# A change to a kernel

A Trainium2 kernel in raw Bass. Each change is traced through the code before it is run; then its result is given, and at the end why.

## The inputs

From the reference program:

~~~python
D_MODEL = 1024
BATCH = 1
SEQ = 512
DEPTH = 2
PLE_DIM = 256
ROPE_THETA = 500000.0
MAX_POS_OFFSET = 4096
A_HEAD_DIM = 64
A_HEADS = D_MODEL // (2 * A_HEAD_DIM)
A_ROT = A_HEAD_DIM // 4
A_PATTERNS = ((128, 1), (512, 4), (2048, 16))
B_HEADS = D_MODEL // 128
B_Q_LORA = 3 * D_MODEL // 8
B_KV_LORA = D_MODEL // 4
B_NOPE = 64
B_ROPE = 32
B_V = 64
C_HEAD_DIM = 64
C_HEADS = D_MODEL // (2 * C_HEAD_DIM)
C_ROT = C_HEAD_DIM // 4
D_FF = 256 * math.ceil(8 * D_MODEL / 3 / 256)
CONV_WIDTH = 3
Q_BLOCK = 128
LN_EPS = 1e-5
RMS_EPS = 1e-6
NEG_INF = -1e30
N_AB = (DEPTH + 1) // 2
N_C = DEPTH // 2
ALPHA = (2 * DEPTH) ** 0.25
BETA = (8 * DEPTH) ** -0.25
A_WIDTH = A_HEADS * A_HEAD_DIM
AB_IN = 3 * A_WIDTH + B_Q_LORA + B_KV_LORA + B_ROPE
AB_MIX = A_WIDTH + B_HEADS * B_V
C_QK = C_HEADS * 2 * C_HEAD_DIM
C_MIX = C_HEADS * 2 * C_HEAD_DIM
N_BRANCH = 4
BRANCH_WIDTH = D_MODEL // N_BRANCH
HEAD_DIM = 64
NSA_HEADS = BRANCH_WIDTH // HEAD_DIM
NSA_CMP_LEN = 32
def setup_inputs(seed=0):
    out = dict(first_inputs(seed))
    for name, value in second_inputs(seed + 1).items():
        if name != "x":
            out[name + "_2"] = value
    return out
def setup_inputs(seed=0):
    import zlib
    import numpy as np
    out = dict(_drawn_inputs(seed))
    spreads = {}
    factors = {'ab_q_norm': 8.0,
     'ab_kv_norm': 8.0,
     'c_subln': 8.0,
     'ffn_conv_b': 7.645,
     'cmp_pos_2': 5.358,
     'cmp_b1_2': 21.996,
     'cmp_b2_2': 8.0}
    for name, (base, spread) in spreads.items():
        noise = np.random.default_rng([zlib.crc32(name.encode()), seed]).standard_normal(out[name].shape)
        drawn = base * np.exp(spread * noise) if base else spread * noise
        out[name] = __import__('jax').numpy.asarray(drawn.astype(out[name].dtype))
    for name, factor in factors.items():
        out[name] = (out[name] * factor).astype(out[name].dtype)
    return out
~~~

## The kernel

This version passes the check below. Parts that the changes do not touch are left out, as marked.

~~~python
import math
from contextlib import ExitStack
import numpy as np
import concourse.bass as bass
from concourse import mybir
F32 = mybir.dt.float32
F32R = mybir.dt.float32r
BF16 = mybir.dt.bfloat16
I32 = mybir.dt.int32
ALU = mybir.AluOpType
ACT = mybir.ActivationFunctionType
AX_X = mybir.AxisListType.X
P = 128
S = 512
D = 1024
KD = D // P
ST = S // P
DEPTH = 2
HD = 64
# ... lines 20 to 51 left out
    for layer in range(DEPTH):
# ... lines 53 to 60 left out
    for layer in range(DEPTH):
# ... lines 62 to 205 left out
        for lo in range(0, P, width):
# ... lines 207 to 232 left out
    for lo in range(0, P, B_ROPE):
# ... lines 234 to 245 left out
    for lo in (0, HD):
# ... lines 247 to 290 left out
    for layer in range(DEPTH):
# ... lines 292 to 304 left out
    for layer in range(DEPTH):
# ... lines 306 to 320 left out
def build(nc, dram, out):
    ctx = ExitStack()
    with ctx:
        def sb(name, shape, dt=F32):
            return ctx.enter_context(nc.sbuf_tensor(name, shape, dt))
        def sem(name):
            return ctx.enter_context(nc.semaphore(name))
# ... lines 328 to 370 left out
        def parts(name, kb, *shape, base=region_at):
            size = 4 * int(np.prod(shape))
            return [nc.alloc_sbuf_tensor_at(f"{name}_{part}", [P, *shape], F32R, offset=base + int(1024 * kb) + i * size)
                    for i, part in enumerate(("hi", "lo"))]
        def parts_at(name, kbs, *shape):
            return [nc.alloc_sbuf_tensor_at(f"{name}_{part}", [P, *shape], F32R, offset=region_at + 1024 * kb)
                    for kb, part in zip(kbs, ("hi", "lo"))]
# ... lines 378 to 388 left out
        moving = parts("moving", 0, KD, S)
# ... lines 390 to 405 left out
        log_count = place(108, ST, S)
        cos_a, sin_a = rope_a[:, 0, :], rope_a[:, 1, :]
        cos_b, sin_b = place(116, S), place(118, S)
        qk_c = place(64, 16, S)
        v_c = place(96, ST, KD * P)
        square = place(64, KD, S)
        hid_kb = 2 * KF
        hid = parts("hid", 32, KF, S)
        conv_t = place(32 + 2 * hid_kb, 2, S)
        gelu_t = place(36 + 2 * hid_kb, 2, S)
        z_ffn = place(16, KD, S)
        square_sum, late_sum, drift, drift_sq = (place(120 + 2 * j, S) for j in range(4))
        square_late = place(0, 4, S)
        gained = parts("gained", 80, KD, S)
        p_in_t = place(40 + 2 * hid_kb, 2, S)
        p_parts = parts("p", 0, 2, S, base=prob_at)
        rope_parts = parts("rope", 4, 2, S, base=prob_at)
        sig_p = place(96, KD, S)
        kcvc = prob[:, 0, :]
        blocks_x = prob[:, 1:3, :].rearrange("p t (l n) -> p (t l) n", n=CMP_N)
        blocks = nc.alloc_sbuf_tensor_at("blocks", [P, CMP_LEN, 2, 2, CMP_N], F32R, offset=region_at + 32 * 1024)
        hid_sum = place(116.5, 2, 2 * CMP_N)
        pool_u, pool_a, pool_b = (place(32 + i * 2 * (PAD + S) / KB, 2, PAD + S) for i in range(3))
        nq = place(64, 2, S)
        ksw = place(68, 2, S)
        fqk = place(72, 4, S)
        v_s = place(80, ST, HD)
        v_w = place(81, ST, HD)
        v_f = place(82, ST, 4 * HD)
        decay_k, decay_q0 = parts("decay", 92, S)
        decay_q1 = nc.alloc_sbuf_tensor_at("decay_q1", [P, S], F32R, offset=region_at + 1024 * 96)
        cmp_p = place(98, S)
        cmp_pt = place(100, S)
        gate_sig = place(121, S)
        vc_bd = place(110, 2, P)
        hid_k = place(111, CMP_N)
        hid_v = place(111.125, 4, CMP_N)
        kc = place(111.625, CMP_N)
        gate_col = place(111.75, ST, 12)
        conv_u = place(112, 2, 2 + S)
        v_t = place(117, S)
        conv_x, conv_b = prob[:, 0:2, :], rstd
        sg = place(64, KD, S)
        sg_raw = [place(kb, S) for kb in (86, 88, 90, 102, 104, 106, 117, 119)]
        branch = parts("branch", 80, KD, S)
        sig_m = place(32, 2, N_BRANCH, S)
        acc = parts_at("acc", (48, 64), KD, S)
        full = [sem(f"slot{i}_full") for i in range(RING)]
        split_hi, split_ready = sem("split_hi"), sem("split_ready")
        hi_ready, parts_ready = sem("hi_ready"), sem("parts_ready")
        x_in = [sem(f"x_in{i}") for i in range(KD // 2)]
        hid_hi, hid_parts = sem("hid_hi"), sem("hid_parts")
        later_in, late_in, unit_set = sem("later_in"), sem("late_in"), sem("unit_set")
        half_done, block_done = sem("half_done"), sem("block_done")
        inputs_in = sem("inputs_in")
        setup_dve, setup_act = sem("setup_dve"), sem("setup_act")
        link_dve, link_act = sem("link_dve"), sem("link_act")
        v_stored = sem("v_stored")
        rope_raw, rope_split, rope_perm, roped = sem("rope_raw"), sem("rope_split"), sem("rope_perm"), sem("roped")
        rope_freed, rope_sined = sem("rope_freed"), sem("rope_sined")
        lat_raw, qb_stored, kb_stored = sem("lat_raw"), sem("qb_stored"), sem("kb_stored")
        squared, summed, std_ready, normed = sem("squared"), sem("summed"), sem("std_ready"), sem("normed")
        scored, maxed, exped, scaled = sem("scored"), sem("maxed"), sem("exped"), sem("scaled")
        turned, pt_stored, weighed, attended = sem("turned"), sem("pt_stored"), sem("weighed"), sem("attended")
        z_ready, mean_ready, centered = sem("z_ready"), sem("mean_ready"), sem("centered")
# ... lines 471 to 476 stand in the diff
        conv_mid2 = sem("conv_mid2")
        p_loaded, ple_sig, ple_term, x_ple = sem("p_loaded"), sem("ple_sig"), sem("ple_term"), sem("x_ple")
        kpe_spread = sem("kpe_spread")
        inverted, p0_scaled = sem("inverted"), sem("p0_scaled")
        c_inverse, c_spread = sem("c_inverse"), sem("c_spread")
        constants_bf = sem("constants_bf")
        stored, prepared, spread = sem("stored"), sem("prepared"), sem("spread")
        compress_step, cleared, gated = sem("compress_step"), sem("cleared"), sem("gated")
        sig_ready, merged, merge_link, x_next = sem("sig_ready"), sem("merged"), sem("merge_link"), sem("x_next")
        out_stored = sem("out_stored")
        T = {}
        T["v"] = Tally([("A", i) for i in range(4)] + [("B", i) for i in range(4)] + [("C", i) for i in range(8)])
        T["squared"], T["summed"], T["std"], T["normed"] = Tally(), Tally(), Tally(), Tally()
        for n in range(5):
            T["squared"].add(("lat", n))
        for j in range(2):
            T["summed"].add(("lat", j)), T["std"].add(("lat", j))
        for n in range(5):
            T["normed"].add(("lat", n))
        def plan_ln(i):
            for n in range(KD):
                T["squared"].add(("ln", i, n)), T["normed"].add(("ln", i, n))
            T["summed"].add(("ln", i)), T["std"].add(("ln", i))
            for n in range(1, KD if i % 2 else KD - 1):
                T["square_added"].add((i, n))
            for n in range(direct(i)):
                T["shifted"].add((i, n))
            for n in range(direct(i), KD):
                T["prescaled"].add((i, n))
        def direct(i):
            return 4 if i % 2 else 5
        T["square_added"], T["shifted"], T["prescaled"] = Tally(), Tally(), Tally()
        plan_ln(0), plan_ln(1)
        for n in range(C_HEADS):
            T["squared"].add(("C", n)), T["normed"].add(("C", n))
        for g in range(2):
            T["summed"].add(("C", g)), T["std"].add(("C", g))
        plan_ln(2), plan_ln(3)
        for i in range(DEPTH + 1):
            for n in range(KD):
                T["squared"].add(("rms", i, n)), T["normed"].add(("rms", i, n))
            T["summed"].add(("rms", i)), T["std"].add(("rms", i))
        T["parts"] = Tally([("x", 0, n) for n in range(KD)] + [("lat", n) for n in range(5)])
        for layer in range(DEPTH):
            keys = [("mix", layer, n) for n in range(KD)] + [("ln", 2 * layer, n) for n in range(KD)]
            keys += [("p", layer)] + [("ln", 2 * layer + 1, n) for n in range(KD)]
            keys += [("x", 1, n) for n in range(KD if layer == 0 else 0)]
            for key in keys:
                T["parts"].add(key)
        for layer in range(DEPTH):
            for key in [*[("gained", layer, n) for n in range(KD)], *[("h2", layer, n) for n in range(KD)], ("blocks", layer)]:
                T["parts"].add(key)
            for t in GATE_ORDER:
                T["parts"].add(("branch", layer, t))
        T["stored"], T["prepared"] = Tally(), Tally()
        for layer in range(DEPTH):
            for key in ["gsig", "fl", "ln", "gcol", "vs", "vw", "fq0", "fq1", "fk0", "fk1", "hidk", "hidv", "pool0", "pool1", "cmp_exp", "fv0", "fv1",
                        "fv2", "fv3", "cx0", "cx1", "cb0", "cb1",
                        "pm0", "pm1", "pm2", "pm3", *[f"sr{t}" for t in range(8)], *[f"sg{t}" for t in GATE_ORDER]]:
                T["stored"].add((key, layer))
            for key in ["kcvc", "small", "kskw", "vsvw", "blocks", "hid", "vc", "decay", "cmp_shift", "cmp_p", "cmp_pt", "pooled",
                        "cu0", "cu1", "convy0", "convy1"]:
                T["prepared"].add((key, layer))
        first_c = TURN_AT[("C", 0), 0]
        def blend_slot(t, c):
# ... lines 542 to 549 left out
        def both(parts, at):
            return parts[0][at], parts[1][at]
# ... lines 552 to 573 left out
        def _(pe):
# ... lines 575 to 585 left out
            def project(key, bank, rhs, ready=None, halfway=None):
                w = arrived(key)
                for k in range(KD):
# ... lines 589 to 593 left out
                    if ready:
                        pe.wait_ge(parts_ready, T["parts"][ready + (k,)])
# ... lines 596 to 599 left out
            def project_pair(first, two_banks, ready):
# ... lines 601 to 603 left out
                for k in range(KD):
# ... lines 605 to 607 left out
                    pe.wait_ge(parts_ready, T["parts"][ready + (k,)])
# ... lines 609 to 638 left out
            def tokens_values(keys, lhs, banks, width, per, ready=None):
                for i, key in enumerate(keys):
                    w = arrived(key)
                    if ready:
                        pe.wait_ge(parts_ready, T["parts"][ready + (i * per + per - 1,)])
# ... lines 644 to 750 left out
            def residual_norm(i):
# ... lines 752 to 763 left out
                if i % 2 == 0:
                    pe.wait_ge(squared, T["squared"][("ln", i, KD - 1)])
# ... lines 766 to 780 left out
            def feed_forward(i):
# ... lines 782 to 784 left out
                project_pair(n0, (psum[0][:], psum[2][:]), ("ln", i - 1))
# ... lines 786 to 837 left out
            def per_layer(layer):
                for n in range(KD):
                    if n == 0:
                        pe.wait_ge(parts_ready, T["parts"][("p", layer)])
# ... lines 842 to 844 left out
                        project_pair(AT[("plegate", layer, 0)], (psum[0][:], psum[1][:]), ("ln", 2 * layer + 1))
# ... lines 846 to 883 left out
            def mixer_b():
                pe.wait_ge(parts_ready, T["parts"][("lat", 4)])
# ... lines 886 to 973 left out
            def compress(layer, i):
                if i == 0:
                    pe.wait_ge(parts_ready, T["parts"][("blocks", layer)])
# ... lines 977 to 1107 left out
            def merge(layer):
                n0 = AT[("merge", layer, 0, 0)]
                per = N_BRANCH + 1
                with pe.Fori(0, KD // 4) as it:
                    for d in range(4):
# ... lines 1113 to 1126 left out
                        pe.wait_ge(parts_ready, T["parts"][("branch", layer, GATE_ORDER[-1])])
# ... lines 1128 to 1172 left out
        def _(act):
            linked = [0]
            def link(ins):
                linked[0] += 1
                ins.then_inc(link_act, 1)
                act.wait_ge(link_act, linked[0])
            def raw(job, dst, src, scale=1.0, bias=None):
                if bias is None:
                    ins = act.activation(dst, src, ACT.Copy, scale=scale)
                else:
                    ins = act.activation(dst, src, ACT.Identity, bias=bias, scale=scale)
                ins.then_inc(rope_raw, 1)
# ... lines 1185 to 1250 left out
                        finish(units[n // ST - 2])
                act.activation(table_in[:, 1:2], col("eps_ln"), ACT.Sqrt)
                for at in turns[-3:]:
                    copy_turned(*at)
                for u in units[-2:]:
                    finish(u)
            def load_p(layer):
                act.dma_start(p_in_t, dram["p_t"][:, layer * 2 * S:layer * 2 * S + 2 * S].rearrange(
                    "p (t s) -> p t s", t=2)).then_inc(p_loaded, 16)
            def setup():
                for i in range(KD // 2):
                    act.dma_start(x[:, 2 * i:2 * i + 2, :], dram["x_t"][:, 2 * i * S:2 * i * S + 2 * S].rearrange(
                        "p (t s) -> p t s", t=2)).then_inc(x_in[i], 16)
                for n in range(KD):
                    act.wait_ge(x_in[n // 2], 16)
                    upper(("x", 0, n), moving[0][:, n, :], x[:, n, :])
                lo = TABS["log_count"]
                act.dma_start(log_count, dram["tables"][:, lo:lo + ST * S].rearrange("p (q k) -> p q k", q=ST)).then_inc(
                    later_in, 16)
                act.dma_start(small_w[:, :], dram["small_w"]).then_inc(later_in, 16)
                act.dma_start(cmp_pos[:, :], dram["cmp_pos"]).then_inc(later_in, 16)
                act.dma_start(b2v[:, :], dram["b2v"]).then_inc(later_in, 16)
                load_p(0)
                act.nop().then_inc(sig_ready, N_BRANCH)
                act.wait_ge(setup_dve, SETUP["rest"])
                act.activation(sin_a, rest[:, 0, :], ACT.Sin)
                act.activation(sin_b, rest[:, 1, :], ACT.Sin)
                act.activation(angle[:, :, :], rest[:, :, :], ACT.Sin, scale=0.5).then_inc(setup_act, 1)
                act.wait_ge(setup_dve, SETUP["lam_sums"])
                act.activation(neg_lam[:, 2:4], neg_lam[:, 0:2], ACT.Exp).then_inc(setup_act, 1)
            def mixer_a():
                values(range(4), ("vA", 3), lambda i: v_ab[:, i, :], lambda i: psum[i])
                act.wait_ge(constants_bf, 3)
                for n in range(5):
                    act.wait_ge(block_done, done(("lat", n)))
                    act.activation(lat[:, n, :], psum[n % 4][:], ACT.Copy).then_inc(lat_raw, 1)
                    act.wait_ge(lat_raw, n + 1)
                    act.activation(lat_square[:, n, :], lat[:, n, :], ACT.Square).then_inc(squared, 1)
                act.wait_ge(block_done, done(("kpe", 0)))
                raw_upper(("kpe",), psum[1][0:B_QK, :])
                for t in range(8):
                    act.wait_ge(block_done, done(("qkA", t)))
                    raw_upper(("qkA", t), psum[t % 4][:], HD ** -0.5 if t < 4 else 1.0)
                    if t == 0:
                        deviation(("lat", 0), psum[6], Q_LORA, col("eps_rms"), 0)
                        deviation(("lat", 1), psum[7], KV_LORA, col("eps_rms"), 1)
            def mixer_b():
                act.wait_ge(block_done, done(("qup", 0)))
                for r in range(2):
                    raw_upper(("qB", r), psum[r][:], B_QK ** -0.5)
                for h in range(B_HEADS):
                    act.wait_ge(block_done, done(("qup", 1 + h // 4)))
                    bank = psum[2 + h // 2 if h < 4 else 4 + h // 2]
                    act.activation(q_b[0:B_NOPE, h, :], bank[HD * (h % 2):HD * (h % 2) + HD, :], ACT.Copy,
                                   scale=B_QK ** -0.5).then_inc(qb_stored, 1)
                act.wait_ge(block_done, done(("kvk", 0)))
                for h in range(B_HEADS):
                    act.activation(k_b[0:B_NOPE, h, :], psum[h // 2][HD * (h % 2):HD * (h % 2) + HD, :],
                                   ACT.Copy).then_inc(kb_stored, 1)
                values(range(4), ("kvv", 0), lambda i: v_ab[:, i, :], lambda i: psum[4 + i])
            def split_mix(layer, last, tiles):
                act.wait_ge(block_done, done(last))
                for n in tiles:
                    act.wait_ge(normed, T["normed"][("C", n)])
                    upper(("mix", layer, n), moving[0][:, n, :], mix[:, n, :])
# ... lines 1316 to 1321 stand in the diff
                src = z_ffn if i % 2 else z
                scaled_ahead(i)
                through_bank = range(1, 4 if i % 2 else KD - 1)
                for n in range(KD):
                    if n < direct(i):
                        act.wait_ge(shifted, T["shifted"][(i, n)])
                    else:
                        act.wait_ge(z_ready, KD * i + n + 1)
                    if n == 0:
                        dst = square_sum
                    elif n in through_bank:
                        if n >= 3:
                            act.wait_ge(square_added, T["square_added"][(i, n - 2)])
                        dst = psum[4 + n % 2][:]
                    else:
                        dst = square_late[:, n - 4, :]
                    act.activation(dst, src[:, n, :], ACT.Square).then_inc(squared, 1)
                act.wait_ge(mean_ready, i + 1)
                act.activation(drift, psum[5][:], ACT.Copy, scale=1.0 / D).then_inc(drift_ready, 1)
                act.wait_ge(drift_ready, i + 1)
                act.activation(drift_sq, drift, ACT.Square).then_inc(drift_squared, 1)
                act.wait_ge(variance, i + 1)
                act.activation(std[:, 0, :], std[:, 1, :], ACT.Sqrt, bias=col("eps_ln")).then_inc(std_ready, 1)
                name = ("ln_mix_b", "ln_ffn_b")[i % 2]
                for n in range(KD):
                    act.wait_ge(normed, T["normed"][("ln", i, n)])
                    act.activation(moving[0][:, n, :], scaled_bank(i, n), ACT.Identity,
                                   bias=col(name, KD * (i // 2) + n)).then_inc(hi_ready, 1)
            def feed_forward(i):
                layer = i // 2
                n0 = AT[("gate", layer, 0)]
                act.wait_ge(p_loaded, 16 * (layer + 1))
                upper(("p", layer), p_parts[0][:, :, :], p_in_t)
                with act.Fori(0, KF // 2) as it:
                    for par in range(2):
                        w1 = COLS["conv_w"] + layer * 3 * KF + KF + par
                        b = COLS["conv_b"] + layer * KF + par
                        act.wait_ge(block_done, 4 * it + (n0 + 2 * par + 1))
                        act.activation(conv_t[:, par, :], psum[par][:], ACT.Identity,
                                       scale=cols[:, bass.ds(2 * it + w1, 1)],
                                       bias=cols[:, bass.ds(2 * it + b, 1)]).then_inc(conv_mid, 1)
                        act.wait_ge(conv_done, 2 * it + (par + 1 + KF * layer))
                        act.activation(gelu_t[:, par, :], conv_t[:, par, :], ACT.Gelu_apprx_tanh).then_inc(gelu_done, 1)
                        act.wait_ge(hid_ready, 2 * it + (par + 3 + KF * layer))
                        act.activation(hid[0][:, 2 * it + par, :], gelu_t[:, par, :], ACT.Copy).then_inc(hid_hi, 1)
            def per_layer(layer):
                for n in range(KD):
                    act.wait_ge(block_done, done(("plegate", layer, n)))
                    act.activation(sig_p[:, n, :], psum[n % 4][:], ACT.Sigmoid).then_inc(ple_sig, 1)
                    if layer and n:
                        gain(0, n - 1)
                if layer:
                    gain(0, KD - 1)
                if layer == 0:
                    act.wait_ge(parts_ready, T["parts"][("p", 0)])
                    load_p(1)
                    for n in range(KD):
                        act.wait_ge(x_ple, n + 1)
                        upper(("x", 1, n), moving[0][:, n, :], x[:, n, :])
                else:
                    act.wait_ge(parts_ready, T["parts"][("p", 1)])
                    act.dma_start(late, dram["tables"][:, TABS["cos2"]:NTABS]).then_inc(late_in, 16)
            def heads_ab(kind):
                if kind == "A":
                    act.activation(table_in[:, 0:1], col("eps_ln"), ACT.Exp)
# ... lines 1387 to 1419 left out
            def project_second(layer):
# ... lines 1421 to 1432 left out
                for c in range(2):
                    rows = slice(HD * c, HD * c + HD)
                    ins = act.activation(blocks[rows, :, 0, c, :], blocks_x[rows], ACT.Copy)
                ins.then_inc(hi_ready, 1)
# ... lines 1437 to 1510 left out
        def _(dve):
            linked = [0]
            def link(ins):
                linked[0] += 1
                ins.then_inc(link_dve, 1)
                dve.wait_ge(link_dve, linked[0])
            def rope_first(job, bank, tile, cos, scale=1.0):
                g, rows = ROPE_AT[job], tile.shape[0]
                hi, lo = (part[0:rows, g % 2, :] for part in rope_parts)
                dve.wait_ge(rope_raw, g + 1)
                dve.scalar_tensor_tensor(out=lo, in0=bank, scalar=scale, in1=hi.bitcast(F32), op0=ALU.mult,
# ... lines 1522 to 1524 left out
            def rope_second(job, tile, sin, outs=None):
# ... lines 1526 to 1531 left out
                for out, at in outs or [(tile, slice(0, rows))]:
                    ins = dve.tensor_tensor(out, bank[at], tile[at], ALU.add)
                ins.then_inc(roped, 1)
            def rope(job, tile, rows, cos, sin, n=S, outs=None):
# ... lines 1536 to 1540 left out
                for out, at in outs or [(tile, slice(0, rows))]:
                    ins = dve.tensor_tensor(out, tile[at], tmp[at], ALU.add)
                ins.then_inc(roped, 1)
            def lower(key, pair, src):
                dve.wait_ge(hi_ready, T["parts"][key])
                dve.tensor_tensor(pair[1], src, pair[0].bitcast(F32), ALU.subtract).then_inc(parts_ready, 1)
# ... lines 1547 to 1551 left out
            def normalize(key, tiles, gains, buf, behind=None, first=None, bank=None):
# ... lines 1553 to 1557 left out
                for n, (dst, src) in enumerate(tiles):
                    if bank is not None and n >= 3:
                        dve.wait_ge(parts_ready, T["parts"][("h2", key[1], n - 3)])
# ... lines 1561 to 1609 left out
            def setup():
# ... lines 1611 to 1616 left out
                def step(ins):
                    n[0] += 1
                    ins.then_inc(setup_dve, 1)
# ... lines 1620 to 1668 left out
            def latent_norms():
                steps = []
                for j, (name, lo, hi) in enumerate((("q_norm", 0, 3), ("kv_norm", 3, 5))):
# ... lines 1672 to 1675 left out
                    for n in range(lo, hi):
# ... lines 1677 to 1679 left out
                        steps.append(scale)
                return steps
            def split_here(key, n, src):
                dve.tensor_copy(moving[0][:, n, :], src).then_inc(hi_ready, 1)
                lower(key, both(moving, np.s_[:, n, :]), src)
            def mixed_steps():
                def split(n):
                    dve.wait_ge(block_done, done(("kvv", 0)))
                    dve.wait_ge(attended, GROUP_AT[("A" if n < 4 else "B", n % 4)] + 1)
                    split_here(("mix", 0, n), n, mix[:, n, :])
                return [(0 if n < 4 else ST * (n - 3) + 4, lambda n=n: split(n)) for n in range(KD)]
            def latent_steps():
                steps = [lambda: rope_second(("qkA", 7), qk_a[:, 7, :], sin_a)]
                for n in range(5):
                    def split(n=n):
                        if n == 0:
                            dve.wait_ge(block_done, done(("qkA", 7)))
                            dve.wait_ge(normed, T["normed"][("lat", 4)])
                        split_here(("lat", n), n, lat[:, n, :])
                    steps.append(split)
                for j in range(B_HEADS // 2):
                    def spread(j=j):
                        dve.wait_ge(roped, ROPE_AT[("kpe",)] + 1)
                        dve.tensor_copy(k_b[B_NOPE:B_QK, 2 * j:2 * j + 2, :], kpe[B_NOPE:B_QK, :].unsqueeze(1).broadcast_to(
                            [B_ROPE, 2, S])).then_inc(kpe_spread, 1)
                    steps.append(spread)
                return steps
            def split_mix(layer, tiles):
                for n in tiles:
                    lower(("mix", layer, n), both(moving, np.s_[:, n, :]), mix[:, n, :])
            def heads_ab(kind):
                if kind == "A":
                    dve.wait_ge(later_in, 16 * N_LATER)
                attention([u for u in UNITS if u[0] == kind], lambda u: mix[:, (0 if u[0] == "A" else 4) + u[1], :],
                          masked=kind == "A", first=latent_steps() if kind == "A" else mixed_steps())
            def add_early(tiles, n, early, summed_all):
                ins = dve.tensor_tensor(early_sum, tiles[:, 0, :] if n == 1 else early_sum, tiles[:, n, :], ALU.add)
                if n == early - 1:
                    ins.then_inc(summed_all, 1)
                else:
                    link(ins)
            def shift(i, n):
                tiles = z_ffn if i % 2 else z
                return dve.scalar_tensor_tensor(out=tiles[:, n, :], in0=psum[6][:], scalar=-1.0 / (EARLY * P),
                                                in1=tiles[:, n, :], op0=ALU.mult, op1=ALU.add)
            def add_squares(i, n):
                dve.wait_ge(squared, T["squared"][("ln", i, n)])
                if n > 1:
                    dve.wait_ge(square_added, T["square_added"][(i, n - 1)])
                src = square_late[:, n - 4, :] if i % 2 and n >= 4 else psum[4 + n % 2][:]
                dve.tensor_tensor(square_sum, src, square_sum, ALU.add).then_inc(square_added, 1)
            def residual(i):
                layer = i // 2
                tiles = z_ffn if i % 2 else z
                def bank_of(n):
                    if i % 2 == 0:
                        dve.wait_ge(block_done, done(("mixout", layer, n)))
                        return psum[n % 4][:]
                    if n < 4:
                        dve.wait_ge(block_done, done(("down", layer, 0, KF // 2 - 1)))
                        return psum[4 + n][:]
                    if n < KD - 1:
                        dve.wait_ge(down_out, 6 * layer + n)
                    else:
                        dve.wait_ge(block_done, done(("down", layer, 1, KF // 2 - 1)))
# ... lines 1745 to 1750 stand in the diff
                    if 0 < n < EARLY:
                        dve.wait_ge(z_ready, KD * i + n + 1)
                        add_early(tiles, n, EARLY, z_summed)
                dve.wait_ge(shift_ready, i + 1)
                dve.wait_ge(z_ready, KD * i + direct(i))
                for n in range(direct(i)):
                    shift(i, n).then_inc(shifted, 1)
                for n in range(direct(i), KD):
                    dve.wait_ge(prescaled, T["prescaled"][(i, n)])
                    ins = shift(i, n)
                link(ins)
                if i % 2:
                    for n in range(1, 4):
                        add_squares(i, n)
                    for n in range(4, KD):
                        add_product(n)
                    for n in range(4, KD):
                        add_squares(i, n)
                    return
                add_squares(i, 1)
                add_squares(i, 2)
                add_product(5)
                add_squares(i, 3)
                dve.wait_ge(z_ready, KD * i + 6)
                link(dve.tensor_tensor(late_sum, z[:, 4, :], z[:, 5, :], ALU.add))
                add_squares(i, 4)
                add_squares(i, 5)
                add_product(6)
                dve.wait_ge(z_ready, KD * i + 7)
                dve.tensor_tensor(late_sum, late_sum, z[:, 6, :], ALU.add).then_inc(late_summed, 1)
                add_squares(i, 6)
                add_product(7)
            def norm(i):
                t = z_ffn if i % 2 else z
                gain, bias = (("ln_mix_g", "ln_mix_b"), ("ln_ffn_g", "ln_ffn_b"))[i % 2]
                def centre(n):
                    dve.scalar_tensor_tensor(out=t[:, n, :], in0=psum[5][:], scalar=-1.0 / D, in1=t[:, n, :],
                                             op0=ALU.mult, op1=ALU.add).then_inc(centered, 1)
                def lower_biased(n):
                    hi, lo = both(moving, np.s_[:, n, :])
                    dve.wait_ge(hi_ready, T["parts"][("ln", i, n)])
                    dve.scalar_tensor_tensor(out=lo, in0=scaled_bank(i, n), scalar=col(bias, KD * (i // 2) + n),
                                             in1=hi.bitcast(F32), op0=ALU.add, op1=ALU.subtract).then_inc(parts_ready, 1)
                dve.wait_ge(drift_ready, i + 1)
                dve.wait_ge(z_ready, KD * i + KD)
                early = 1 if i % 2 else 2
                for n in range(early):
                    centre(n)
                dve.wait_ge(drift_squared, i + 1)
                dve.wait_ge(summed, T["summed"][("ln", i)])
                dve.scalar_tensor_tensor(out=std[:, 1, :], in0=psum[7][:], scalar=1.0 / D, in1=drift_sq, op0=ALU.mult,
                                         op1=ALU.subtract).then_inc(variance, 1)
                for n in range(early, CENTRED):
                    centre(n)
                dve.wait_ge(std_ready, T["std"][("ln", i)])
                inverse(rstd[:, 0, :], std[:, 0, :], slice(0, P))
                dve.wait_ge(centered, CENTRED * (i + 1))
                for n in range(KD):
                    if n >= 2:
                        lower_biased(n - 2)
                        dve.wait_ge(parts_ready, T["parts"][("ln", i, n - 2)])
                    if n >= CENTRED:
                        dve.wait_ge(recentered, (KD - CENTRED) * i + n - CENTRED + 1)
                    dve.scalar_tensor_tensor(out=scaled_bank(i, n), in0=t[:, n, :], scalar=col(gain, KD * (i // 2) + n),
# ... lines 1815 to 1824 stand in the diff
                w = COLS["conv_w"] + layer * 3 * KF
                lower(("p", layer), both(p_parts, np.s_[:, :, :]), p_in_t)
                with dve.Fori(0, KF // 2) as it:
                    for par in range(2):
                        f1 = par + 1 + KF * layer
                        c, a = conv_t[:, par, :], psum[par]
                        dve.wait_ge(conv_mid, 2 * it + f1)
                        dve.scalar_tensor_tensor(out=c[:, 1:S], in0=a[:, 0:S - 1],
                                                 scalar=cols[:, bass.ds(2 * it + (w + par), 1)], in1=c[:, 1:S],
                                                 op0=ALU.mult, op1=ALU.add).then_inc(conv_mid2, 1)
                        dve.wait_ge(conv_mid2, 2 * it + f1)
                        dve.scalar_tensor_tensor(out=c[:, 0:S - 1], in0=a[:, 1:S],
                                                 scalar=cols[:, bass.ds(2 * it + (w + 2 * KF + par), 1)], in1=c[:, 0:S - 1],
                                                 op0=ALU.mult, op1=ALU.add).then_inc(conv_done, 1)
                        dve.wait_ge(gelu_done, 2 * it + f1)
                        dve.wait_ge(block_done, 4 * it + (n0 + 2 * par + 2))
                        dve.tensor_tensor(gelu_t[:, par, :], gelu_t[:, par, :], psum[2 + par][:],
                                          ALU.mult).then_inc(hid_ready, 1)
                        dve.wait_ge(hid_hi, 2 * it + f1)
# ... lines 1844 to 1849 stand in the diff
                    dve.wait_ge(block_done, done(("pleproj", layer, n // 4)))
                    dve.tensor_tensor(psum[4 + n % 4][:], sig_p[:, n, :], psum[4 + n % 4][:], ALU.mult).then_inc(ple_term, 1)
                    dve.wait_ge(ple_term, KD * layer + n + 1)
                    dve.tensor_tensor(x[:, n, :], x[:, n, :], psum[4 + n % 4][:], ALU.add).then_inc(x_ple, 1)
                    if layer and n:
                        lower_gained(0, n - 1)
                        if n < KD - 1:
                            add_square(0, n - 1)
                if layer:
                    last_gained(0)
                for n in range(KD if layer == 0 else 0):
                    lower(("x", 1, n), both(moving, np.s_[:, n, :]), x[:, n, :])
            def mixer_c():
                for t in range(16):
                    if t:
                        rope_second(("qkC", t - 1), qk_c[:, t - 1, :], sin_a)
                    rope_first(("qkC", t), psum[t % 4][:], qk_c[:, t, :], cos_a, HD ** -0.5 if t < 8 else 1.0)
            def heads_c():
                turns = [(u, i) for u in UNITS if u[0] == "C" for i in range(ST)]
                def invert(n):
                    t = TURN_AT[turns[n]]
                    at = 2 * (t % 4)
                    dve.wait_ge(exped, 2 * t + 2)
                    link(dve.reciprocal(rownorm[:, at:at + 2], rowsum[:, at:at + 2]))
                    dve.tensor_tensor(rownorm[:, at:at + 2], rownorm[:, at:at + 2], neg_lam[:, 4:6], ALU.mult).then_inc(inverted, 1)
                def blend(n):
                    t = TURN_AT[turns[n]]
                    at = 2 * (t % 4)
                    dve.wait_ge(inverted, n + 1)
                    dve.wait_ge(p0_scaled, n + 1)
                    dve.scalar_tensor_tensor(out=blend_slot(t, 0), in0=blend_slot(t, 1), scalar=rownorm[:, at + 1:at + 2],
                                             in1=blend_slot(t, 0), op0=ALU.mult, op1=ALU.add).then_inc(scaled, 2)
                for n, turn in enumerate(turns):
                    t = TURN_AT[turn]
                    dve.wait_ge(scored, t + 1)
                    dve.tensor_reduce(negmax[:, 2 * (t % 4):2 * (t % 4) + 2], banks[:, 2 * (t % 2):2 * (t % 2) + 2, :], AX_X, ALU.max,
                                      negate=True).then_inc(maxed, 2)
                    if n == 0:
                        rope_second(("qkC", 15), qk_c[:, 15, :], sin_a)
                    if n >= 2:
                        blend(n - 2)
                    if n >= 1:
                        invert(n - 1)
                last = len(turns) - 1
                blend(last - 1)
                invert(last)
                blend(last)
                for g in range(2):
                    dve.wait_ge(std_ready, T["std"][("C", g)])
                    link(dve.transpose(rstd[:, g, :], std[:, g, :]))
                    link(dve.reciprocal(inverse_tmp[:, :], rstd[:, g, :].rearrange("p (b r) -> p b r", r=32)[:, :, 0]))
                    ins = dve.transpose(rstd[:, g, :], inverse_tmp[:, :].unsqueeze(2).broadcast_to([P, S // 32, 32]))
                    ins.then_inc(c_inverse, 1)
                    dve.wait_ge(c_inverse, g + 1)
                for n in range(C_HEADS):
                    dve.wait_ge(c_spread, n + 1)
                    dve.scalar_tensor_tensor(out=mix[:, n, :], in0=mix[:, n, :], scalar=neg_lam[:, 6:7],
                                             in1=psum[4 + n % 4][:], op0=ALU.mult, op1=ALU.mult).then_inc(normed, 1)
                    if n:
                        split_mix(1, (n - 1,))
                split_mix(1, (C_HEADS - 1,))
            def lower_gained(i, n):
                hi, lo = both(gained, np.s_[:, n, :])
                dve.wait_ge(hi_ready, T["parts"][("gained", i, n)])
                if i == 0:
                    dve.wait_ge(x_ple, KD * DEPTH - KD + n + 1)
                dve.scalar_tensor_tensor(out=lo, in0=x[:, n, :], scalar=col("norm2_g", KD * i + n), in1=hi.bitcast(F32),
                                         op0=ALU.mult, op1=ALU.subtract).then_inc(parts_ready, 1)
# ... lines 1918 to 1945 left out
            def project_second(layer):
# ... lines 1947 to 1951 left out
                dve.wait_ge(parts_ready, T["parts"][("h2", layer, KD - 1)])
# ... lines 1953 to 1958 left out
                for j in range(2):
                    ins = dve.tensor_tensor(
                        blocks_x[:, 16 * j:16 * j + 16, 0:CMP_N - 1], by_16[:, :, j:j + CMP_N - 1],
                        pos[:, 16 * j:16 * j + 16].unsqueeze(2).broadcast_to([P, 16, CMP_N - 1]), ALU.add)
                ins.then_inc(prepared, 1)
                dve.wait_ge(hi_ready, T["parts"][("blocks", layer)])
                for c in range(2):
                    rows = slice(HD * c, HD * c + HD)
                    ins = dve.tensor_tensor(blocks[rows, :, 1, c, :], blocks_x[rows], blocks[rows, :, 0, c, :].bitcast(F32),
                                            ALU.subtract)
                ins.then_inc(parts_ready, 1)
# ... lines 1970 to 1979 left out
                for h in range(4):
                    rows = slice(32 * h, 32 * h + 32)
                    ins = dve.tensor_tensor(vc_bd[rows, h // 2, HD * (h % 2):HD * (h % 2) + HD], psum[3][rows, 0:HD],
                                            b2v[rows, layer * HD:layer * HD + HD], ALU.add)
                ins.then_inc(prepared, 1)
                rope(("kc", layer), kc, P, tab("cos2c", CMP_N), tab("sin2c", CMP_N), CMP_N)
                stored_at("ln")
# ... lines 1987 to 1989 left out
                hi, lo = decay_q1[:, :], mix[:, 6, :]
                link(dve.tensor_copy(hi, mix[:, 7, :]))
                link(dve.tensor_tensor(lo, mix[:, 7, :], hi.bitcast(F32), ALU.subtract))
                for name, rows in (("fox_k", decay_k[:, :]), ("fox_q0", decay_q0[:, :]), ("fox_q1", decay_q1[:, :])):
                    link(dve.tensor_scalar(rows, hi.bitcast(F32), col(name, 0), col(name, 2), ALU.mult, ALU.add))
                    ins = dve.scalar_tensor_tensor(out=rows, in0=lo, scalar=col(name, 1), in1=rows.bitcast(F32), op0=ALU.mult,
                                                   op1=ALU.add)
                ins.then_inc(prepared, 1)
                dve.wait_ge(compress_step, 4 * layer + 3)
                for odd in range(2):
# ... lines 2000 to 2002 left out
                    ins = dve.tensor_tensor(
                        std[:, 1, :].rearrange("p (a b n) -> p a b n", b=2, n=CMP_N)[:, :, odd, :], s8,
                        best.unsqueeze(2).broadcast_to([P, 8, CMP_N]), ALU.add)
                ins.then_inc(prepared, 1)
# ... lines 2007 to 2067 left out
            def merge(layer):
# ... lines 2069 to 2076 left out
                with dve.Fori(0, KD // 4) as it:
                    for d in range(4):
# ... lines 2079 to 2081 left out
                        for i in range(N_BRANCH):
                            ins = dve.tensor_tensor(t[:, i, :], t[:, i, :], psum[4 + i][:], ALU.mult)
                        ins.then_inc(merge_link, 1)
                        dve.wait_ge(merge_link, 16 * it + (4 * d + 1 + 32 * layer))
                        ins = dve.tensor_tensor(t[:, 0:2, :], t[:, 0:2, :], t[:, 2:4, :], ALU.add)
                        ins.then_inc(merge_link, 1)
                        dve.wait_ge(merge_link, 16 * it + (4 * d + 2 + 32 * layer))
                        ins = dve.tensor_tensor(t[:, 0, :], t[:, 0, :], t[:, 1, :], ALU.add)
                        ins.then_inc(merge_link, 1)
                        dve.wait_ge(merge_link, 16 * it + (4 * d + 3 + 32 * layer))
                        hi, lo = both(acc, np.s_[:, 4 * it + d, :])
                        dve.tensor_copy(hi, t[:, 0, :]).then_inc(merge_link, 1)
                        dve.wait_ge(merge_link, 16 * it + (4 * d + 4 + 32 * layer))
                        dve.tensor_tensor(lo, t[:, 0, :], hi.bitcast(F32), ALU.subtract).then_inc(merged, 1)
# ... lines 2096 to 2117 left out
        def _(pool):
# ... lines 2119 to 2131 left out
            def split_blocks(lo, hi):
                with pool.Fori(lo // RING, hi // RING) as it:
# ... lines 2134 to 2148 left out
            def split_up_to(lo, hi):
                even = min(-(-lo // RING) * RING, hi)
                for n in range(lo, even):
                    split(n % RING, n, (16 * (n // RING) + 16, n - RING + 1))
                whole = max(hi // RING * RING, even)
                if whole > even:
                    split_blocks(even, whole)
                for n in range(whole, hi):
# ... lines 2157 to 2178 left out
~~~

## The check

Each version is built for the chip and then run in the instruction-level simulator with its race detector on. The run must end, and the outputs must be finite and agree with the reference within bounds. A version can fail by a data race, a semaphore race, a deadlock, NaN or inf, wrong values, a read of memory that it has not written, or a refusal by the build. The simulator fills memory that was never written with NaN and refuses most reads of bytes that still belong to an earlier tile.

## Change 1, to the kernel above

~~~diff
--- before.py
+++ after.py
@@ -471,6 +471,7 @@
         z_summed, squares_summed = sem("z_summed"), sem("squares_summed")
         shift_ready, shifted, prescaled, down_out = sem("shift_ready"), sem("shifted"), sem("prescaled"), sem("down_out")
         square_added, late_summed, variance = sem("square_added"), sem("late_summed"), sem("variance")
+        x_joined = sem("x_joined")
         drift_squared, drift_ready, recentered = sem("drift_squared"), sem("drift_ready"), sem("recentered")
         conv_mid, conv_done, gelu_done, hid_ready = (sem("conv_mid"), sem("conv_done"), sem("gelu_done"),
                                                      sem("hid_ready"))
@@ -1316,6 +1317,8 @@
             def scaled_ahead(i):
                 tiles = z_ffn if i % 2 else z
                 act.wait_ge(block_done, done(("down", i // 2, 0, 0) if i % 2 else ("mixout", i // 2, 0)))
+                if i % 2:
+                    act.wait_ge(x_joined, i // 2 + 1)
                 for n in range(direct(i), KD):
                     act.activation(tiles[:, n, :], x[:, n, :], ACT.Copy, scale=ALPHA).then_inc(prescaled, 1)
             def norm_squares(i):
@@ -1745,6 +1748,8 @@
                     return psum[n - 4][:]
                 def add_product(n):
                     dve.tensor_tensor(tiles[:, n, :], bank_of(n), tiles[:, n, :], ALU.add).then_inc(z_ready, 1)
+                if i % 2:
+                    dve.wait_ge(x_joined, layer + 1)
                 for n in range(direct(i)):
                     dve.scalar_tensor_tensor(out=tiles[:, n, :], in0=x[:, n, :], scalar=ALPHA, in1=bank_of(n),
                                              op0=ALU.mult, op1=ALU.add).then_inc(z_ready, 1)
@@ -1815,10 +1820,14 @@
                                              in1=rstd[:, 0, :], op0=ALU.mult, op1=ALU.mult).then_inc(normed, 1)
                 lower_biased(KD - 2)
                 lower_biased(KD - 1)
-                dve.wait_ge(parts_ready, T["parts"][("ln", i, KD - 1)])
+                if i % 2:
+                    dve.wait_ge(parts_ready, T["parts"][("ln", i, KD - 1)])
+                    join_parts()
+            def join_parts():
                 for n in range(KD):
                     hi, lo = both(moving, np.s_[:, n, :])
-                    dve.tensor_tensor(x[:, n, :], hi.bitcast(F32), lo.bitcast(F32), ALU.add)
+                    ins = dve.tensor_tensor(x[:, n, :], hi.bitcast(F32), lo.bitcast(F32), ALU.add)
+                return ins
             def feed_forward(i):
                 layer = i // 2
                 n0 = AT[("gate", layer, 0)]
@@ -1844,6 +1853,7 @@
                         tile = 2 * it + par
                         dve.tensor_tensor(hid[1][:, tile, :], gelu_t[:, par, :], hid[0][:, tile, :].bitcast(F32),
                                           ALU.subtract).then_inc(hid_parts, 1)
+                join_parts().then_inc(x_joined, 1)
             def per_layer(layer):
                 for n in range(KD):
                     dve.wait_ge(ple_sig, KD * layer + n + 1)
~~~

### Trace

1. The diff, hunk by hunk.
 - New semaphore `x_joined`.
 - ACT `scaled_ahead(i)`: for odd `i` a wait `x_joined >= i // 2 + 1` comes before the reads of `x` and the writes of `z_ffn[:, 4..7, :]`.
 - DVE `residual(i)`: for odd `i` a wait `x_joined >= layer + 1` comes before the reads of `x` and the writes of `z_ffn[:, 0..3, :]`.
 - DVE `norm(i)`: the wait on `parts_ready` and the join `x = hi + lo` stay for odd `i` only. The join moves into `join_parts()`, which reads both halves of `moving`, writes `x` and returns its last instruction.
 - DVE `feed_forward(i)`: after the `Fori`, `join_parts().then_inc(x_joined, 1)`.

2. Counting `x_joined`. The new call sits at the indentation of `with dve.Fori(0, KF // 2)`, so it runs once per `feed_forward`, not KF // 2 times. PE's `project_pair(n0, ..., ("ln", i - 1))` shows that `feed_forward` takes the odd index (1, then 3). Layer 0 gives value 1 and layer 1 gives value 2. ACT waits 1 // 2 + 1 = 1 and 3 // 2 + 1 = 2; DVE waits layer + 1 = 1 and 2. The counts agree. Only DVE increments the semaphore, nothing clears it, and a second increment cannot stand in for the first. For even `i` neither wait is issued, so nothing waits at `i = 0` before a join exists.

3. Addresses. `moving = parts("moving", 0, KD, S)` has 4 * 8 * 512 = 16384 bytes per half per partition: hi at 0 to 16 KiB, lo at 16 to 32 KiB of the region. `z_ffn = place(16, KD, S)`, if `place` counts KiB from the same base, covers 16 to 32 KiB, the lo half exactly. `square_late = place(0, 4, S)` covers 0 to 8 KiB, part of hi. With the join delayed, the lo half must survive the whole feed-forward. Does anything overwrite it first?

4. Writers during the loop. KF = 2816 / 128 = 22, so `hid_kb` = 44 and `hid` runs from 32 to 120 KiB. `conv_t` is at 120 to 124, `gelu_t` at 124 to 128, `p_in_t` at 128 to 132. `p_parts` lies at `prob_at`, a base outside this layout. The printed ACT and DVE loops write only these, so `moving` is not touched inside the loop. The destinations of the left-out Pool lines are not visible.

5. `z_ffn` written by ACT. `scaled_ahead(1)` waits on `done(("down", 0, 0, 0))`, which alone would not cover the late join: PE can finish the first down block while DVE is still joining. The added `act.wait_ge(x_joined, 1)` comes before all four writes, n = 4..7, and x_joined reaches 1 only on completion of the eighth join. The overlap with lo is closed for reads, and the read of new `x` is closed by the same wait.

6. Does x_joined on the eighth instruction cover the first seven? The increment fires at completion of `n = 7`. The Trainium skill's VectorE page says the queue is strict FIFO and that a next op does not start until the 8-stage pipe empties. It also warns that this does not make an immediate same-engine read safe without a semaphore; here every reader waits on a semaphore carried by the last op, and tiles 0 to 6 have at least one further op behind them. The suspicion closes.

7. `z_ffn` written by DVE. `residual(1)` writes `tiles[:, 0..3, :]`, on lo tiles 0..3, and reads `x[:, 0..3, :]`. Both follow `dve.wait_ge(x_joined, layer + 1)`, a wait on DVE's own completed join, so both the read-after-write on `x` and the write-after-read on lo are ordered.

8. `square_late` by ACT. `norm_squares(1)` calls `scaled_ahead(i)` first, so the Square writes at n = 4..7 into 0 to 8 KiB come after the wait on x_joined. The join's hi reads are finished.

9. The removed wait. For even `i`, `dve.wait_ge(parts_ready, T["parts"][("ln", i, KD - 1)])` no longer stands between `lower_biased(7)` and the join. Is the lo half complete before the join reads it? PE's pair for the first gate and up waits `parts_ready` for `ready + (k,)`, k up to 7, before completing its block. ACT waits `block_done >= n0 + 1` before `conv_mid`, and DVE waits `conv_mid`, then `block_done >= n0 + 2` in the first trip. Through PE and ACT the join therefore follows completion of the last `lower_biased`. The hi half is ACT's, and `lower_biased` waits `hi_ready` for each n. The intended order holds without the removed wait.

10. Did the removed wait guard something else? The next DVE lines are `lower(("p", layer), ...)`, which waits on `hi_ready` and writes `p_parts[1]`, not bytes of the ln parts. The conv instructions touch `conv_t`, at 120 to 124, where `square_sum` and `late_sum` lived; ACT writes `conv_t` first, after `block_done`, behind all `lower_biased` by the chain of step 9. Nothing depends on the removed wait.

11. Who reads `x` between `norm(0)` and the late join? PE's gate and up use `moving`. ACT in `feed_forward` reads `p_in_t`, `psum`, `conv_t`, `gelu_t` and `cols`. DVE reads no `x` in the loop. The first printed readers are `scaled_ahead(1)` and `residual(1)`, both gated. Of the old readers of `x`, ACT `scaled_ahead(0)` raised `prescaled`, awaited in `residual(0)`, and the reads of `residual(0)` itself raised `z_ready`, awaited there too; the overwrite is safe.

12. Deadlock. ACT reaches the new wait after its own `feed_forward` loop, since `norm_squares(i)` uses the down product. DVE reaches the join after its loop, whose last trip (it = 10, par = 1) waits for `hid_hi`, given by ACT's last trip, and for gate and up blocks from PE. PE's down matmuls need `hid_parts`, which DVE gives before the join. The join itself waits on nothing, so x_joined always arrives. No cycle.

13. Odd norms and `x` afterwards. For `i = 1` and `i = 3` the wait and join stay in place, through `join_parts()` without an increment, as the old lines had. `per_layer` reads `x[:, n, :]` behind waits on `ple_sig`, `block_done` and `ple_term`. PE's first plegate pair waits for the ln parts; for the in-order join before it, the `ple_term` increment and its wait stand between the join and the add, with other DVE ops after the eighth join tile. This closes.

14. Legality and names. `join_parts` is defined beside `norm` in the DVE body before any call runs, and `ins` is returned after the loop. The operands are the old fp32 SBUF tensors in identical form. One more semaphore of the 256 on the core, of which some are reserved: the printed list is under a hundred.

15. Weighing. The riskiest new access is ACT's write of `z_ffn[:, 4..7, :]` onto the lo half that the delayed join still reads; `act.wait_ge(x_joined, i // 2 + 1)` closes it. The values of `x` are unchanged, since hi and lo persist. What remains is an unseen writer of 0 to 32 KiB or reader of `x` in left-out lines. The forecast is that the version passes.

Verdict before the run: it passes the check (chance of passing: 91 in 100).

### Result

The version passed the check.

## Why change 1 passed

A near version failed with a data race:

~~~text
RaceCondition: Single-core race (core 0)
READ(x) without proper synchronization with prior op WRITE(x) which is DVE instruction #449, but this READ is only synchronized with DVE instructions through #448.
Prior Instruction I-12648 : DVE TensorTensor out=[dt.float32@x_set:[[4096, 128], [1, 512]]] in=[dt.float32@moving_hi_49_set:[[4096, 128], [1, 512]], dt.float32@moving_lo_50_set:[[4096, 128], [1, 512]]] op=AluOpType.add 
[cut]
~~~

From that version to this one:

~~~diff
--- before.py
+++ after.py
@@ -1749,4 +1749,6 @@
                 def add_product(n):
                     dve.tensor_tensor(tiles[:, n, :], bank_of(n), tiles[:, n, :], ALU.add).then_inc(z_ready, 1)
+                if i % 2:
+                    dve.wait_ge(x_joined, layer + 1)
                 for n in range(direct(i)):
                     dve.scalar_tensor_tensor(out=tiles[:, n, :], in0=x[:, n, :], scalar=ALPHA, in1=bank_of(n),
~~~

The change moves the even-norm join `x = hi + lo` from the end of `norm` to the end of DVE's `feed_forward`, directly before `residual(i)` for odd `i`. That makes the join's last write and the first read of `x` neighbours on one engine. The place most likely to break is `residual`: its `scalar_tensor_tensor` takes `in0=x[:, n, :]`. The line that keeps it right is `dve.wait_ge(x_joined, layer + 1)`, met by the increment on the last join instruction, `join_parts().then_inc(x_joined, 1)`.

The near version differs in the hunk shown, which adds exactly that wait. Its message names a DVE `TensorTensor` add of `moving_hi` and `moving_lo` into `x`, instruction #449, and a read of `x` synchronized only through #448. The reader is not named in the part shown; the only lines that differ put a DVE wait directly before the `scalar_tensor_tensor` in `residual` that reads `x`, and the version with them passes, so that is the read they order. DVE queue order did not count as synchronization for the checker.

The rule comes from the message and from the Trainium skill's VectorE page: the DRAIN does not make a same-engine read-after-write safe, and a semaphore does. ACT's accesses are ordered by `act.wait_ge(x_joined, i // 2 + 1)`, placed before its reads of `x` and its writes of `z_ffn` over the lo half.

On a chip. No chip run of this version is shown, and a pass in the simulator leaves that open.

The trace in hindsight. The forecast was right. Step 7 decided it: `residual` reads `x` after "a wait on DVE's own completed join", the very line the near version lacks. Step 15 ranked ACT's write of `z_ffn` as the riskiest access; the near version's fault was step 7's pair instead.

Step 10 holds in "where `square_sum` and `late_sum` lived": places 120 + 2 * j put `square_sum` at 120 and `late_sum` at 122; it omits `drift` and `drift_sq`, which at 124 and 126 lie under `gelu_t`. Step 6 misattributes the strict FIFO to the VectorE page; the TensorE and PSUM pages state it, and the VectorE page adds that a next op that is not held starts earlier. Its conclusion rests on the strict FIFO that those pages state, with every reader waiting on the semaphore.

Step 3 assumed that `place` counts from the region's base, and step 4 left Pool's destinations unseen. The pass settles for the simulator that no access there raced.

To carry over. When a write is moved next to its reader on VectorE, check for a semaphore wait that covers the last write's completion, or an explicit drain, and check that every other engine reading the result or reusing the source bytes is ordered behind that write too, by its own wait or through an engine that waited.
